# A change to a kernel

A Trainium2 kernel in Tile for eight cores. Each change is traced through the code before it is run; then its result is given, and at the end why.

## The inputs

From the reference program:

~~~python
D_MODEL = 1024
BATCH = 1
SEQ = 256
DEPTH = 2
N_MIXERS = 2
N_SSM_LAYERS = (DEPTH + 1) // 2
N_ATTN_LAYERS = DEPTH // 2
SSM_WIDTH = D_MODEL
SSM_GROUP = 16
SSM_GROUPS = SSM_WIDTH // SSM_GROUP
SSM_STATE = 64
DT_MIN = 1e-3
DT_MAX = 1e-1
HEAD_DIM = 128
N_HEADS = D_MODEL // HEAD_DIM
ATTN_WIDTH = N_HEADS * HEAD_DIM
ROT_DIM = HEAD_DIM // 4
ROPE_THETA = 500000.0
MOBA_BLOCK = 256
MOBA_TOPK = 3
Q_CHUNK = 128
NORM_EPS = 1e-6
kernel_name = "hybrid_s5_moba_interleaved"
~~~

The reference program's inputs, by name, type and shape, before any split over the cores:

~~~text
x: bfloat16 [1, 256, 1024]
norm_g: bfloat16 [2, 1024]
ssm_w_in: bfloat16 [1, 1024, 2048]
ssm_a_re: bfloat16 [1, 64, 64]
ssm_a_im: bfloat16 [1, 64, 64]
ssm_log_dt: bfloat16 [1, 64]
ssm_b_re: bfloat16 [1, 64, 64, 16]
ssm_b_im: bfloat16 [1, 64, 64, 16]
ssm_c_re: bfloat16 [1, 64, 16, 64]
ssm_c_im: bfloat16 [1, 64, 16, 64]
ssm_d: bfloat16 [1, 1024]
ssm_w_glu: bfloat16 [1, 1024, 1024]
ssm_b_glu: bfloat16 [1, 1024]
ssm_w_out: bfloat16 [1, 1024, 1024]
attn_w_in: bfloat16 [1, 1024, 4096]
attn_q_gain: bfloat16 [1, 128]
attn_k_gain: bfloat16 [1, 128]
attn_w_out: bfloat16 [1, 1024, 1024]
~~~

## The kernel

This version passes the check below.

~~~python
import math
from concourse import mybir
import concourse.bass as bass
A = mybir.AluOpType
AF = mybir.ActivationFunctionType
F32 = mybir.dt.float32
BF = mybir.dt.bfloat16
HF = mybir.dt.float16
I32 = mybir.dt.int32
X = mybir.AxisListType.X
EPS = 1e-6
MAGIC = 12582912.0
TWO_PI = 6.2831845
T = 4
NCH = 256 // T
HC = NCH // 2
NP = T + 1
def input_shard_spec():
    S = ("core_a", "core_b", "hbm")
    return {
        "x": (None, None, S),
        "norm_g": (None, S),
        "ssm_a_re": (None, S, None),
        "ssm_a_im": (None, S, None),
        "ssm_log_dt": (None, S),
        "ssm_b_re": (None, S, None, None),
        "ssm_b_im": (None, S, None, None),
        "ssm_c_re": (None, S, None, None),
        "ssm_c_im": (None, S, None, None),
        "ssm_d": (None, S),
        "ssm_w_glu": (None, None, S),
        "ssm_b_glu": (None, S),
        "ssm_w_out": (None, None, S),
        "attn_w_out": (None, None, S),
    }
def bc(ap, axis, shape):
    return ap.unsqueeze(axis).broadcast_to(shape)
def kernel(tc, ins, outs):
    nc = tc.nc
    V, S, G, PE, SY = nc.vector, nc.scalar, nc.gpsimd, nc.tensor, nc.sync
    out = outs[0]
    D = mybir.DependencyInfo(mybir.DependencyClass.Sync, mybir.DependencyReason.DATA)
    with tc.sbuf_pool(name="sb", bufs=1) as sb, tc.psum_pool(name="ps", bufs=1) as pp:
        def st(name, shape, dt=F32):
            return sb.tile(shape, dt, name=name)
        def pt(name, shape, tag, dt=F32):
            return pp.tile(shape, dt, name=name, tag="b%d" % tag)
        def ex(name, dt=HF):
            return [st(name + str(b), [128, 8, 128], dt) for b in range(2)]
        x_all, y_all, y2_all, h_all, o_all, f_all = ex("x_all"), ex("y_all"), ex("y2_all"), ex("h_all"), ex("o_all"), ex("f_all", BF)
        ssx_all = st("ssx_all", [128, 8, 2])
        ssh_all = [st("ssh_all%d" % b, [128, 8, 1]) for b in range(2)]
        shared = [t[:] for t in x_all + y_all + y2_all + h_all + o_all + f_all + ssh_all] + [ssx_all[:]]
        with tc.manual_schedule(), tc.collective(replica_groups=[list(range(8))], sems=15, shared_outs=shared) as cc:
            seq = [0]
            def gather(dst, src, repeat="R p f -> S p R f", sizes=None):
                n = seq[0]
                seq[0] += 1
                cc.remote_dma_broadcast_einops(dst, src, remote_sem=cc.sems[n], repeat=repeat, sizes=sizes)
                trig = cc.last_trigger
                cc.wait_inc(cc.sems[n], 16, acquire=[dst])
                return trig
            def gather_rows(dst, src):
                return gather(dst, src, "R (q k) f -> S (R q) k f", {"k": 8})
            def after(ins_, trg):
                tc.add_manual_dep(ins_.ins, trg.ins.name, D, reason="after send")
            def groups4(name):
                return ins[name][0].rearrange("(i g) p -> (g p) i", g=2)
            ldt, mk = st("ldt", [1, 8], BF), st("mk", [1, 2, 128], BF)
            x_nat = st("x_nat", [128, 2, 128], BF)
            ng = st("ng", [128, 2], BF)
            lib, lrb = st("lib", [128, 4], BF), st("lrb", [128, 4], BF)
            Bn = [st("Bn%d" % r, [128, 4, 16], BF) for r in range(2)]
            def load_b(eng, r):
                eng.dma_start(out=Bn[r][:], in_=ins["ssm_b_im" if r else "ssm_b_re"][0].rearrange("(i g) p c -> (g p) i c", g=2))
            S.preload_act_table_set("exp_and_others")
            SY.dma_start(out=ldt[:], in_=ins["ssm_log_dt"][:, :])
            SY.dma_start(out=lrb[:], in_=groups4("ssm_a_re"))
            SY.dma_start(out=lib[:], in_=groups4("ssm_a_im"))
            SY.dma_start(out=x_nat[:], in_=ins["x"][0].rearrange("(b p) n -> p b n", p=128))
            SY.dma_start(out=ng[:], in_=ins["norm_g"].rearrange("l p -> p l"))
            load_b(SY, 1)
            load_b(SY, 0)
            pid = SY.partition_id()
            spid = S.partition_id()
            w_u, w_z = ([st("w_%s%d" % (n, j), [128, 4, 128], BF) for j in range(2)] for n in "uz")
            wsrc = ins["ssm_w_in"][0].rearrange("(p k) (h n) -> p h k n", p=128, h=2)
            def load_win(t, h, j):
                e, n = (SY, pid) if h else (S, spid)
                return e.dma_start(out=t[j][:], in_=wsrc[:, h, 4 * j:4 * j + 4, bass.ds(n * 128, 128)])
            Cn = [st("Cn%d" % r, [128, 64], BF) for r in range(2)]
            wrm = st("wrm", [128, 512], BF)
            V.memset(wrm[:], 0.0)
            ident, idh = st("ident", [128, 128], BF), st("idh", [128, 128], HF)
            V.memset(ident[:], 1.0)
            rfi, pos, pcol = st("rfi", [128, 16]), st("pos", [128, 2]), st("pcol", [128, 2], I32)
            cst, rf = st("cst", [128, 16]), st("rf", [128, 16])
            V.memset(cst[:, 9:10], -math.log(2 * math.pi))
            V.memset(mk[:], 0.0)
            for g in range(2):
                V.memset(mk[:, g, 64 * g:64 * g + 64], 1.0)
            kmp, kmr = st("kmp", [128, NP]), st("kmr", [128, NCH])
            G.affine_select(out=ident[:], in_=ident[:], compare_op=A.is_equal, fill=0.0, base=0,
                            pattern=[[-1, 128]], channel_multiplier=1)
            G.iota(rfi[:], pattern=[[1, 16]], base=0, channel_multiplier=0, allow_small_or_imprecise_dtypes=True)
            G.iota(pos[:], pattern=[[128, 2]], base=0, channel_multiplier=1, allow_small_or_imprecise_dtypes=True)
            G.iota(kmp[:], pattern=[[1, NP]], base=0, channel_multiplier=0, allow_small_or_imprecise_dtypes=True)
            G.iota(kmr[:], pattern=[[T, NCH]], base=0, channel_multiplier=0, allow_small_or_imprecise_dtypes=True)
            G.iota(pcol[:, 0:1], pattern=[[0, 1]], base=0, channel_multiplier=1)
            for r, n in ((0, "ssm_c_re"), (1, "ssm_c_im")):
                G.dma_start(out=Cn[r][:], in_=ins[n][0].rearrange("g c p -> (g c) p"))
            S.activation(rf[:], rfi[:], AF.Exp, scale=-math.log(500000.0) / 16.0, bias=cst[:, 9:10])
            load_win(w_u, 0, 0)
            ra, rt = st("ra", [128, 2, 2, 16]), st("rt", [128, 2, 16])
            for b in range(2):
                S.activation(ra[:, 1, b], rf[:], AF.Copy, scale=pos[:, b:b + 1])
            V.memset(cst[:, 4:8], -0.5)
            V.memset(cst[:, 8:9], math.pi / 2)
            V.memset(cst[:, 10:11], EPS / 2)
            W = [st("W%d" % r, [128, T, 4, 2, 16], BF) for r in range(2)]
            tb = [st("tb%d" % b, [128, 2, 128], HF) for b in range(2)]
            cmask = st("cmask", [128, 128], BF)
            Vt = st("Vt", [128, T, 2, 4, 2, 16], BF)
            Kl = st("Kl", [128, T, 32], BF)
            MT = st("MT", [128, 2, 4, NCH])
            Q = [st("Q%d" % j, [128, 2, 4, NCH + 2], BF) for j in range(2)]
            mag = st("mag", [128, NP, 4])
            V.memset(Vt[:], 0.0)
            V.tensor_copy(idh[:], ident[:])
            for r in range(2):
                V.memset(W[r][:], 0.0)
            def warm(t, n):
                for _ in range(n):
                    PE.matmul(t[:], wrm[:, 0:128], wrm[:], start=True, stop=True)
            def bank(name, tag, n):
                t = pt(name, [128, 512], tag)
                warm(t, n)
                return t[:, 0:128]
            for j in range(2):
                V.memset(Q[j][:, :, :, 0:2], 0.0)
            pmask = st("pmask", [128, 2])
            V.tensor_scalar(pcol[:, 1:2], pcol[:, 0:1], 4, 1, op0=A.logical_shift_right, op1=A.bitwise_and)
            V.tensor_copy(pmask[:, 1:2], pcol[:, 1:2])
            V.tensor_scalar(pmask[:, 0:1], pmask[:, 1:2], -1.0, 1.0, op0=A.mult, op1=A.add)
            dt_, dtp, phi, t0, t1, den, rden, ivr, ivi = (st("sm%d" % j, [128, 4])[:] for j in range(9))
            u_ps = [pt("u_ps%d" % b, [128, 512], 4 + b) for b in range(2)]
            warm(u_ps[0], 2)
            xt_ps = pt("xt_ps", [128, 2, 128], 0, BF)
            dt_ps = pt("dt_ps", [128, 4], 1)
            xg = [st("xg%d" % b, [128, 128], HF) for b in range(2)]
            ssx = st("ssx", [128, 2])
            scr, scr2 = st("scr", [128, 128], BF), st("scr2", [128, 128], BF)
            for g in range(2):
                PE.matmul(dt_ps[:], mk[:, g], ldt[:].rearrange("o (i g) -> o g i", g=2)[:, g], start=(g == 0), stop=(g == 1))
            S.activation(dt_, dt_ps[:], AF.Exp)
            S.activation(dtp, dt_ps[:], AF.Exp, bias=cst[:, 9:10])
            load_win(w_u, 0, 1)
            db, bg = st("db", [128, 1], BF), st("bg", [128, 1], BF)
            SY.dma_start(out=db[:], in_=ins["ssm_d"].rearrange("l p -> p l"))
            SY.dma_start(out=bg[:], in_=ins["ssm_b_glu"].rearrange("l p -> p l"))
            warm(u_ps[0], 3)
            for b in range(2):
                PE.transpose(xt_ps[:, b], x_nat[:, b], ident[:])
            rs0, rs0b = st("rs0", [128, 4]), st("rs0b", [128, 2])
            angp, angpt = st("angp", [128, 2, NP, 4]), st("angpt", [128, NP, 4])
            angr, angrt = st("angr", [128, 2, 4, NCH]), st("angrt", [128, 4, NCH])
            abp, klr = st("abp", [128, 2, NP, 4]), st("klr", [128, NP, 4])
            rotb = st("rotb", [128, 3, 4, NCH], BF)
            rcs = st("rcs", [128, 2, 2, 16])
            shp = [128, NP, 4]
            V.tensor_tensor(klr[:], bc(lrb[:], 1, shp), bc(kmp[:], 2, shp), op=A.mult)
            V.tensor_tensor(den, lrb[:], lrb[:], op=A.mult)
            V.tensor_tensor(klr[:], klr[:], bc(dt_, 1, shp), op=A.mult)
            S.activation(mag[:], klr[:], AF.Exp)
            S.preload_act_table_set("trig_and_small")
            V.tensor_tensor(phi, lib[:], dtp, op=A.mult)
            V.tensor_tensor(t1, lib[:], lib[:], op=A.mult)
            V.tensor_tensor(angp[:, 1], bc(phi, 1, shp), bc(kmp[:], 2, shp), op=A.mult)
            V.tensor_scalar(t0, phi, MAGIC, MAGIC, op0=A.add, op1=A.subtract)
            V.tensor_tensor(den, den, t1, op=A.add)
            V.tensor_scalar(angpt[:], angp[:, 1], MAGIC, MAGIC, op0=A.add, op1=A.subtract)
            V.tensor_tensor(phi, phi, t0, op=A.subtract)
            G.tensor_tensor(angr[:, 1], bc(phi, 2, [128, 4, NCH]), bc(kmr[:], 1, [128, 4, NCH]), op=A.mult)
            for b, sc in enumerate((scr, scr2)):
                V.scalar_tensor_tensor(sc[:], x_nat[:, b], 1.0 / 1024, x_nat[:, b], op0=A.mult, op1=A.mult, accum_out=ssx[:, b:b + 1])
            ngf = st("ngf", [128, 1])
            G.tensor_copy(ngf[:], ng[:, 1:2])
            trig = gather(ssx_all[:], ssx[:])
            V.tensor_tensor(angp[:, 1], angp[:, 1], angpt[:], op=A.subtract)
            V.reciprocal(rden, den)
            V.tensor_scalar(rt[:], ra[:, 1], MAGIC, MAGIC, op0=A.add, op1=A.subtract)
            V.scalar_tensor_tensor(angp[:, 0], angp[:, 1], -1.0, angp[:, 1], op0=A.mult, op1=A.max)
            for b in range(2):
                V.tensor_scalar(xg[b][:], xt_ps[:, b], ng[:, 0:1], None, op0=A.mult)
            V.tensor_tensor(ivr, lrb[:], rden, op=A.mult)
            V.tensor_tensor(ivi, lib[:], rden, op=A.mult)
            V.tensor_tensor(ra[:, 1], ra[:, 1], rt[:], op=A.subtract)
            mgr, mgi = st("mgr", [128, NP, 4]), st("mgi", [128, NP, 4])
            V.tensor_tensor(mgr[:], mag[:], bc(ivr, 1, [128, NP, 4]), op=A.mult)
            V.tensor_tensor(mgi[:], mag[:], bc(ivi, 1, [128, NP, 4]), op=A.mult)
            gather_rows(x_all[0][:], xg[0][:])
            gather_rows(x_all[1][:], xg[1][:])
            for j in range(2):
                after(load_win(w_z, 1, j), trig)
            w_glu, w_out, w_ao = (st(n, [128, 8, 128], BF) for n in ("w_glu", "w_out", "w_ao"))
            w_at = [st("w_at%d" % q, [128, 8, 2, 128], BF) for q in range(2)]
            asrc = ins["attn_w_in"][0].rearrange("(p k) (q n) -> p q k n", p=128, q=4)
            def load_wat(q, k0=0, k1=8):
                return SY.dma_start(out=w_at[q // 2][:, k0:k1, q % 2], in_=asrc[:, q, k0:k1, bass.ds(pid * 128, 128)])
            SY.dma_start(out=w_glu[:], in_=ins["ssm_w_glu"][0].rearrange("(p k) n -> p k n", p=128))
            gb = st("gb", [128, 2, 128], BF)
            SY.dma_start(out=gb[:, 0], in_=ins["attn_q_gain"][:, :].broadcast_to([128, 128]))
            SY.dma_start(out=gb[:, 1], in_=ins["attn_k_gain"][:, :].broadcast_to([128, 128]))
            SY.dma_start(out=w_out[:], in_=ins["ssm_w_out"][0].rearrange("(p k) n -> p k n", p=128))
            load_wat(0)
            load_wat(1)
            load_wat(2)
            def sincos(dst, ang):
                S.activation(ang[:, 0], ang[:, 1], AF.Abs)
                S.activation(dst[:, 1], ang[:, 1], AF.Sin, scale=TWO_PI)
                S.activation(dst[:, 0], ang[:, 0], AF.Sin, scale=-TWO_PI, bias=cst[:, 8:9])
            S.activation(abp[:, 1], angp[:, 1], AF.Sin, scale=TWO_PI)
            S.activation(abp[:, 0], angp[:, 0], AF.Sin, scale=-TWO_PI, bias=cst[:, 8:9])
            f1, f2, sF = (st(n, [128, 2, NP, 4]) for n in ("f1", "f2", "sF"))
            Fk = [st("Fk%d" % r, [128, T, 4], BF) for r in range(2)]
            shF = [128, 2, NP, 4]
            V.tensor_tensor(f1[:], abp[:], bc(mgr[:], 1, shF), op=A.mult)
            V.tensor_tensor(f2[:], abp[:], bc(mgi[:], 1, shF), op=A.mult)
            V.tensor_reduce(rs0[:, 0:2], ssx_all[:].rearrange("p r b -> p b r"), axis=X, op=A.add)
            V.tensor_tensor(sF[:, 0], f1[:, 0], f2[:, 1], op=A.add)
            V.tensor_tensor(sF[:, 1], f1[:, 1], f2[:, 0], op=A.subtract)
            V.tensor_scalar(rs0b[:], rs0[:, 0:2], EPS, None, op0=A.add)
            G.tensor_tensor(rs0[:, 2:4], rs0b[:], cst[:, 4:6], op=A.pow)
            for r in range(2):
                V.tensor_tensor(Fk[r][:], sF[:, r, 1:], sF[:, r, 0:T], op=A.subtract)
            shW = [128, T, 4, 16]
            wt = [st("wt%d" % j, shW, BF) for j in range(4)]
            Bb = [bc(Bn[r][:], 1, shW) for r in range(2)]
            Fb = [bc(Fk[r][:], 3, shW) for r in range(2)]
            def wcomb(r, op):
                for g in range(2):
                    P0 = slice(64 * g, 64 * g + 64)
                    V.tensor_tensor(W[r][P0, :, :, g], wt[2 * r][P0], wt[2 * r + 1][P0], op=op)
            G.tensor_tensor(wt[2][:], Bb[1], Fb[0], op=A.mult)
            V.tensor_tensor(wt[0][:], Bb[0], Fb[0], op=A.mult)
            V.tensor_tensor(wt[1][:], Bb[1], Fb[1], op=A.mult)
            V.tensor_scalar(angrt[:], angr[:, 1], MAGIC, MAGIC, op0=A.add, op1=A.subtract)
            wcomb(0, A.subtract)
            V.tensor_tensor(wt[3][:], Bb[0], Fb[1], op=A.mult)
            wcomb(1, A.add)
            G.tensor_tensor(angr[:, 1], angr[:, 1], angrt[:], op=A.subtract)
            u_n = [st("u_n%d" % b, [128, 128], HF) for b in range(2)]
            uT = st("uT", [128, NCH, T], HF)
            W_ps = [pt("W_ps%d" % r, [128, T, 128], 2 + r, BF) for r in range(2)]
            Wt = [st("Wt%d" % r, [128, T, 128], BF) for r in range(2)]
            uT_ps = [pt("uT_ps%d" % b, [128, 128], 1 if b else 7, HF) for b in range(2)]
            def proj(b):
                for k in range(8):
                    PE.matmul(u_ps[b][:, 0:128], x_all[b][:, k], w_u[k // 4][:, k % 4], start=(k == 0), stop=(k == 7))
            def unorm(b):
                S.activation(u_n[b][:], u_ps[b][:, 0:128], AF.Copy, scale=rs0[:, 2 + b:3 + b])
            def utrans(b):
                PE.transpose(uT_ps[b][:], u_n[b][:], idh[:])
            def ucopy(b):
                S.copy(uT[:, HC * b:HC * b + HC].rearrange("p j t -> p (j t)"), uT_ps[b][:])
            def wtrans(r):
                for k in range(T):
                    PE.transpose(W_ps[r][:, k], W[r][:, k].rearrange("p i g c -> p (i g c)"), ident[:])
            Cm = [st("Cm%d" % r, [128, 2, 64], BF) for r in range(2)]
            C_ps = pt("C_ps", [128, 2, 4, 2, 16], 6, BF)
            Cc = [st("Cc%d" % r, [128, 4, 16], BF) for r in range(3)]
            def cmask2(r):
                for g in range(2):
                    S.activation(Cm[r][:, g], Cn[r][:], AF.Copy, scale=pmask[:, g:g + 1])
            cmask2(0)
            cmask2(1)
            xg2 = st("xg2", [128, 2, 128])
            S.activation(xg2[:], xt_ps[:], AF.Copy, scale=ngf[:])
            warm(u_ps[0], 8)
            proj(0)
            unorm(0)
            for r in range(2):
                PE.transpose(C_ps[:, r].rearrange("p i g c -> p (i g c)"), Cm[r][:].rearrange("p g q -> p (g q)"), ident[:])
            for r in range(2):
                for g in range(2):
                    P0 = slice(64 * g, 64 * g + 64)
                    S.copy(Cc[r][P0], C_ps[P0, r, :, g])
            for g in range(2):
                P0 = slice(64 * g, 64 * g + 64)
                S.activation(Cc[2][P0], C_ps[P0, 0, :, g], AF.Copy, scale=-1.0)
            proj(1)
            unorm(1)
            utrans(0)
            wtrans(0)
            utrans(1)
            wtrans(1)
            ucopy(0)
            sincos(rcs, ra)
            ucopy(1)
            sincos(rotb, angr)
            V.tensor_tensor(abp[:], abp[:], bc(mag[:], 1, [128, 2, NP, 4]), op=A.mult)
            V.tensor_copy(Wt[0][:], W_ps[0][:])
            V.tensor_copy(Wt[1][:], W_ps[1][:])
            shV = [128, T, 4, 16]
            vt = [st("vt%d" % j, shV, BF) for j in range(4)]
            Ab = [bc(abp[:, r, 1:], 3, shV) for r in range(2)]
            Cb = [bc(Cc[r][:], 1, shV) for r in range(3)]
            dbf, dd, hb, zh = st("dbf", [128, 1]), st("dd", [128, 128], BF), st("hb", [128, 1]), st("zh", [128, 2])
            G.tensor_copy(dbf[:], db[:])
            G.tensor_scalar(zh[:], rs0[:, 2:4], 0.5, None, op0=A.mult)
            G.tensor_scalar(hb[:], bg[:], 0.5, None, op0=A.mult)
            for r in (1, 0):
                E = G if r else V
                E.tensor_tensor(vt[2 * r][:], Cb[r], Ab[0], op=A.mult)
                E.tensor_tensor(vt[2 * r + 1][:], Cb[1 + r], Ab[1], op=A.mult)
                for g in range(2):
                    P0 = slice(64 * g, 64 * g + 64)
                    G.tensor_tensor(Vt[P0, :, r, :, g], vt[3 if r else 0][P0], vt[2 if r else 1][P0], op=A.subtract)
            Xp = [pt("Xp%d" % i, [128, 2, NCH], (0, 4, 5, 2)[i]) for i in range(4)]
            for r in range(2):
                for t in range(T):
                    for i in range(4):
                        R = slice(32 * i, 32 * i + 32)
                        PE.matmul(Xp[i][:, r], Wt[r][R, T - 1 - t], uT[R, :, t], start=(t == 0), stop=(t == T - 1),
                                  tile_position=(32 * i, 0))
            Pt = [st("Pt%d" % r, [128, 4, NCH], BF) for r in range(2)]
            rr = st("rr", [128, 2, 2, 4, NCH], BF)
            Xs = st("Xs", [128, 2, 2, NCH], BF)
            for i in range(2):
                S.copy(Xs[:, :, i], Xp[i][:])
            for n, src, o in ((1, Xp[3][:], 3), (1, Xp[2][:], 2), (2, Xs[:].rearrange("p r i j -> p r (i j)"), 0)):
                shp = [128, 2, 2, n * NCH]
                V.tensor_tensor(rr[:, :, :, o:o + n].rearrange("p c r i j -> p c r (i j)"), bc(src, 1, shp),
                                bc(rotb[:, 0:2, o:o + n].rearrange("p c i j -> p c (i j)"), 2, shp), op=A.mult)
            S.copy(MT[:], mag[:, T].unsqueeze(1).unsqueeze(3).broadcast_to([128, 2, 4, NCH]))
            C0 = st("C0", [128, 2, 4, 2, 16], BF)
            S.copy(C0[:, 0], C_ps[:, 0])
            S.activation(C0[:, 1], C_ps[:, 1], AF.Copy, scale=-1.0)
            S.activation(rotb[:, 2], angr[:, 1], AF.Sin, scale=-TWO_PI)
            V.memset(MT[:, :, :, 0:1], 0.0)
            V.tensor_tensor(Pt[0][:], rr[:, 0, 0], rr[:, 1, 1], op=A.add)
            V.tensor_tensor(Pt[1][:], rr[:, 0, 1], rr[:, 1, 0], op=A.subtract)
            Rs = [st("Rs%d" % r, [128, 4, NCH], BF) for r in range(2)]
            for r in range(2):
                V.tensor_tensor_scan(Rs[r][:].rearrange("p i j -> p (i j)"), MT[:, r].rearrange("p i j -> p (i j)"),
                                     Pt[r][:].rearrange("p i j -> p (i j)"), initial=0.0, op0=A.mult, op1=A.add)
            for r in range(2):
                V.tensor_tensor(Q[0][:, r, :, 2:], Rs[r][:], rotb[:, 0], op=A.mult)
                V.tensor_tensor(Q[1][:, r, :, 2:], Rs[r][:], rotb[:, 1 + r], op=A.mult)
            z_ps = [pt("z_ps%d" % b, [128, 128], 7 if b else 1) for b in range(2)]
            zt, sz = ([st(n + str(b), [128, 128], d) for b in range(2)] for n, d in (("zt", F32), ("sz", HF)))
            for b in range(2):
                for k in range(8):
                    PE.matmul(z_ps[b][:], x_all[b][:, k], w_z[k // 4][:, k % 4], start=(k == 0), stop=(k == 7))
            K_ps = pt("K_ps", [128, T, 32], 6)
            for i in range(4):
                R = slice(32 * i, 32 * i + 32)
                for k in range(T):
                    for r in range(2):
                        PE.matmul(K_ps[R, k], W[r][:, k, i].rearrange("p g c -> p (g c)"), C0[:, r, i].rearrange("p g c -> p (g c)"),
                                  start=(r == 0), stop=(r == 1), tile_position=(0, 32 * i))
            S.activation(dd[:], ident[:], AF.Copy, scale=dbf[:])
            S.copy(Kl[:], K_ps[:])
            S.preload_act_table_set("gelu_apprx_tanh_and_others")
            for b in range(2):
                G.memset(tb[b][:], 0.0)
            G.memset(cmask[:], 0.0)
            G.affine_select(out=cmask[:], in_=cmask[:], compare_op=A.is_ge, fill=-1e30, base=0,
                            pattern=[[-1, 128]], channel_multiplier=1)
            y_ps = [bank("y_ps%d" % b, 3 + b, (1 - b) * 3).rearrange("p (j t) -> p j t", t=T) for b in range(2)]
            for b in range(2):
                S.activation(zt[b][:], z_ps[b][:], AF.Tanh, scale=zh[:, b:b + 1])
            yT = [st("yT%d" % b, [128, 128], HF) for b in range(2)]
            for b in range(2):
                J = slice(HC * b, HC * b + HC)
                PE.matmul(y_ps[b][:], dd[:], uT[:, J], start=True, stop=False)
                for k in range(T):
                    for i in range(4):
                        R = slice(32 * i, 32 * i + 32)
                        PE.matmul(y_ps[b][R, :, k:T], Kl[R, k], uT[R, J, 0:T - k], start=False, stop=False,
                                  tile_position=(32 * i, 32 * i))
            for n, (r, q) in enumerate(((0, Q[0][:, 0]), (1, Q[1][:, 0]), (1, Q[0][:, 1]), (0, Q[1][:, 1]))):
                for b in range(2):
                    for t in range(T):
                        for i in range(4):
                            R = slice(32 * i, 32 * i + 32)
                            PE.matmul(y_ps[b][R, :, t], Vt[:, t, r, i].rearrange("p g c -> p (g c)"),
                                      q[:, i, 1 + HC * b:1 + HC * b + HC],
                                      start=False, stop=(n == 3 and t == T - 1), tile_position=(0, 32 * i))
            for b in range(2):
                act = S.activation(yT[b][:], y_ps[b][:].rearrange("p j t -> p (j t)"), AF.Gelu_apprx_tanh)
                gather_rows(y_all[b][:], yT[b][:])
            after(load_wat(3, 0, 4), act)
            ctab, stab = st("ctab", [128, 2, 2, 128]), st("stab", [128, 2, 2, 2, 16])
            for b in range(2):
                for h in range(2):
                    shp = [128, 2, 16]
                    G.tensor_tensor(ctab[:, b, :, 16 * h:16 * h + 16], gb[:, :, 16 * h:16 * h + 16], bc(rcs[:, 0, b], 1, shp), op=A.mult)
                    G.tensor_tensor(stab[:, b, :, h], gb[:, :, 16 - 16 * h:32 - 16 * h], bc(rcs[:, 1, b], 1, shp), op=A.mult)
            G.tensor_scalar(stab[:, :, :, 0], stab[:, :, :, 0], -1.0, None, op0=A.mult)
            for b in range(2):
                G.tensor_copy(ctab[:, b, :, 32:], gb[:, :, 32:])
            sT_ps = pt("sT_ps", [128, 2, 128], 2, HF)
            szT = st("szT", [128, 2, 128], HF)
            wz = [st("wz%d" % b, [128, 128]) for b in range(2)]
            for b in range(2):
                V.tensor_scalar(zt[b][:], zt[b][:], 1.0, rs0[:, 2 + b:3 + b], op0=A.add, op1=A.mult)
                V.tensor_tensor(sz[b][:], z_ps[b][:], zt[b][:], op=A.mult)
                PE.transpose(sT_ps[:, b], sz[b][:], idh[:])
            S.activation(szT[:], sT_ps[:], AF.Copy, scale=0.25)
            for b in range(2):
                V.tensor_tensor(wz[b][:], yT[b][:], szT[:, b], op=A.mult)
            g_ps = [bank("g_ps%d" % b, 5 * b, (1 - b) * 3) for b in range(2)]
            th, y2 = ([st(n + str(b), [128, 128], d) for b in range(2)] for n, d in (("th", F32), ("y2", HF)))
            for b in range(2):
                for k in range(8):
                    PE.matmul(g_ps[b][:], w_glu[:, k], y_all[b][:, k], start=(k == 0), stop=(k == 7))
                act = S.activation(th[b][:], g_ps[b][:], AF.Tanh, scale=0.5, bias=hb[:])
                V.scalar_tensor_tensor(y2[b][:], th[b][:], 1.0, wz[b][:], op0=A.add, op1=A.mult)
                gather_rows(y2_all[b][:], y2[b][:])
            after(load_wat(3, 4, 8), act)
            S.preload_act_table_set("exp_and_others")
            h_ps = [bank("h_ps%d" % b, 6 - 4 * b, (1 - b) * 5) for b in range(2)]
            hn_ps = [pt("hn_ps%d" % b, [128, 128], 3 + b) for b in range(2)]
            hg = [st("hg%d" % b, [128, 128], HF) for b in range(2)]
            h_nat = [st("h_nat%d" % b, [128, 128]) for b in range(2)]
            ssh = [st("ssh%d" % b, [128, 1]) for b in range(2)]
            def hT(b):
                for k in range(8):
                    PE.matmul(h_ps[b][:], w_out[:, k], y2_all[b][:, k], start=(k == 0), stop=(k == 7))
                V.scalar_tensor_tensor(hg[b][:], h_ps[b][:], ng[:, 1:2], xg2[:, b], op0=A.mult, op1=A.add)
                gather_rows(h_all[b][:], hg[b][:])
            def hN(b):
                for k in range(8):
                    PE.matmul(hn_ps[b][:], y2_all[b][:, k], w_out[:, k], start=(k == 0), stop=(k == 7))
            def hS(b):
                V.tensor_tensor(h_nat[b][:], hn_ps[b][:], x_nat[:, b], op=A.add)
                S.activation(scr[:], h_nat[b][:], AF.Square, accum_out=ssh[b][:])
                gather(ssh_all[b][:], ssh[b][:])
            hT(0)
            hN(0)
            hS(0)
            hT(1)
            hN(1)
            hS(1)
            def two(name, shape, dt=F32):
                return [st(name + str(b), shape, dt) for b in range(2)]
            k_ps = [pt("k_ps%d" % b, [128, 128], (1, 0)[b]) for b in range(2)]
            q_ps = [pt("q_ps%d" % b, [128, 128], (7, 5)[b]) for b in range(2)]
            vz_ps = [[None, None], [None, None]]
            mx, nm, lsum, rl, rv = (two(n, [128, 1]) for n in ("mx", "nm", "lsum", "rl", "rv"))
            pin, pw = st("pin", [128, 6]), st("pw", [128, 6])
            def col(t, j):
                return t[:, j:j + 1]
            rq, rk, hf = ([col(pw, j) for j in js] for js in ((2, 4), (0, 3), (1, 5)))
            m4 = [col(pin, 1), col(pin, 5)]
            ss = st("ss", [128, 6])
            ms = two("ms", [128, 8])
            sqs = [two("sqs%d" % b, [128, 128], BF) for b in range(2)]
            raw, dg = two("raw", [128, 2, 128], HF), two("dg", [128, 128], HF)
            qkT = two("qkT", [128, 2, 128], HF)
            vn, zt2, zu2, sz2 = two("vn", [128, 128], HF), two("zt2", [128, 128]), two("zu2", [128, 128]), two("sz2", [128, 128], HF)
            p = two("p", [128, 256], HF)
            szT2 = two("szT2", [128, 128], HF)
            pT = two("pT", [128, 2, 128], HF)
            oz = two("oz", [128, 128], HF)
            fin = two("fin", [128, 128], BF)
            s_ps = [None, None]
            def mmk(b):
                for k in range(8):
                    PE.matmul(k_ps[b][:], h_all[b][:, k], w_at[0][:, k, 1], start=(k == 0), stop=(k == 7))
            def mmq(b):
                for k in range(8):
                    PE.matmul(q_ps[b][:], h_all[b][:, k], w_at[0][:, k, 0], start=(k == 0), stop=(k == 7))
            def mmv(b, j, k0=0, k1=8):
                for k in range(k0, k1):
                    PE.matmul(vz_ps[b][j][:], h_all[b][:, k], w_at[1][:, k, j], start=(k == 0), stop=(k == 7))
            def stats(b):
                S.activation(ms[b][:], ssh_all[b][:, :, 0], AF.Identity, scale=1.0 / 256, bias=cst[:, 10:11], accum_out=m4[b])
            def square(b, j):
                c = (2, 4)[b] if j == 0 else (0, 3)[b]
                return S.activation(sqs[b][j][:], (k_ps if j else q_ps)[b][:], AF.Square, accum_out=col(ss, c))
            def norm(b, j):
                c = (2, 4)[b] if j == 0 else (0, 3)[b]
                V.scalar_tensor_tensor(col(pin, c), m4[b], 32 * EPS, col(ss, c), op0=A.mult, op1=A.add)
            def powers(j):
                G.tensor_tensor(pw[:, j:j + 2], pin[:, j:j + 2], cst[:, 4:6], op=A.pow)
            def rope(b, j, parts=(0, 1)):
                src = (k_ps if j else q_ps)[b]
                if 0 in parts:
                    V.tensor_tensor(raw[b][:, j], src[:], ctab[:, b, j], op=A.mult)
                if 1 in parts:
                    V.tensor_tensor(tb[b][:, j, 0:32].rearrange("p (h e) -> p h e", h=2), src[:, 0:32].rearrange("p (h e) -> p h e", h=2)[:, ::-1], stab[:, b, j], op=A.mult)
            def kdiag(b):
                V.tensor_scalar(dg[b][:], idh[:], rk[b], 128.0 ** 0.5, op0=A.mult, op1=A.mult)
            def trans(b, j):
                t = pt("t_ps%d%d" % (b, j), [128, 128], 3 + j)
                m = dg[b] if j else idh
                PE.matmul(t[:], raw[b][:, j], m[:], start=True, stop=False)
                PE.matmul(t[:], tb[b][:, j], m[:], start=False, stop=True)
                S.copy(qkT[b][:, j], t[:])
            def vgate(b):
                S.activation(vn[b][:], vz_ps[b][0][:], AF.Copy, scale=rv[b][:])
            def rvs(b):
                G.tensor_scalar(rv[b][:], hf[b], 2.0, None, op0=A.mult)
            def zgate(b):
                S.activation(zt2[b][:], vz_ps[b][1][:], AF.Tanh, scale=hf[b])
                G.tensor_scalar(zu2[b][:], zt2[b][:], 1.0, hf[b], op0=A.add, op1=A.mult)
            def recl(b):
                V.reciprocal(rl[b][:], lsum[b][:])
            def ztrans(b):
                if b:
                    V.tensor_scalar(dg[0][:], idh[:], rl[b][:], None, op0=A.mult)
                else:
                    V.scalar_tensor_tensor(sz2[b][:], zu2[b][:], rl[b][:], vz_ps[b][1][:], op0=A.mult, op1=A.mult)
            def ztrans2(b):
                zT_ps[b] = pt("zT_ps%d" % b, [128, 128], (6, 2)[b], F32 if b else HF)
                if b:
                    PE.matmul(zT_ps[b][:], sz2[b][:], dg[0][:], start=True, stop=True)
                else:
                    PE.transpose(zT_ps[b][:], sz2[b][:], idh[:])
                (S.copy if b else V.tensor_copy)(szT2[b][:], zT_ps[b][:])
            def scores(b):
                n = 128 * (b + 1)
                s_ps[b] = pt("s_ps%d" % b, [128, 256], 1 - b)
                if b:
                    PE.matmul(s_ps[b][:, 0:128], qkT[b][:, 0], qkT[0][:, 1], start=True, stop=True)
                PE.matmul(s_ps[b][:, n - 128:n], ident[:], cmask[:], start=True, stop=False)
                PE.matmul(s_ps[b][:, n - 128:n], qkT[b][:, 0], qkT[b][:, 1], start=False, stop=True)
                V.tensor_reduce(mx[b][:], s_ps[b][:, 0:n], axis=X, op=A.max)
            def rownm(b):
                V.tensor_scalar(nm[b][:], mx[b][:], rq[b], -1.0, op0=A.mult, op1=A.mult)
            def expo(b):
                n = 128 * (b + 1)
                S.activation(p[b][:, 0:n], s_ps[b][:, 0:n], AF.Exp, scale=rq[b], bias=nm[b][:], accum_out=lsum[b][:])
            def soft(b):
                pT_ps = pt("pT_ps%d" % b, [128, 2, 128], 3 + b, HF)
                for kb in range(b + 1):
                    PE.transpose(pT_ps[:, kb], p[b][:, 128 * kb:128 * kb + 128], idh[:])
                if b:
                    S.copy(pT[b][:], pT_ps[:])
                else:
                    V.tensor_copy(pT[b][:, 0:1], pT_ps[:, 0:1])
            o_ps, zT_ps = [None, None], [None, None]
            def outbank(b, n):
                o_ps[b] = bank("o_ps%d" % b, (7, 5)[b], n)
            def outmm(b):
                for kb in range(b + 1):
                    PE.matmul(o_ps[b][:], vn[kb][:], pT[b][:, kb], start=(kb == 0), stop=(kb == b))
            def outgate(b):
                V.tensor_tensor(oz[b][:], o_ps[b][:], szT2[b][:], op=A.mult)
                gather_rows(o_all[b][:], oz[b][:])
            mmk(0)
            stats(0)
            square(0, 1)
            mmq(0)
            norm(0, 1)
            powers(0)
            rope(0, 1)
            square(0, 0)
            mmk(1)
            norm(0, 0)
            stats(1)
            act = square(1, 1)
            after(SY.dma_start(out=w_ao[:], in_=ins["attn_w_out"][0].rearrange("(p k) n -> p k n", p=128)), act)
            mmq(1)
            rope(0, 0)
            rope(1, 1, (0,))
            norm(1, 1)
            powers(2)
            square(1, 0)
            rope(1, 1, (1,))
            kdiag(0)
            rvs(0)
            vz_ps[0][1] = pt("z_ps20", [128, 128], 6)
            mmv(0, 1)
            rope(1, 0)
            norm(1, 0)
            powers(4)
            kdiag(1)
            trans(0, 0)
            trans(0, 1)
            vz_ps[1][1] = pt("z_ps21", [128, 128], 2)
            mmv(1, 1, 0, 4)
            trans(1, 0)
            scores(0)
            rownm(0)
            trans(1, 1)
            zgate(0)
            mmv(1, 1, 4, 8)
            scores(1)
            expo(0)
            zgate(1)
            rvs(1)
            recl(0)
            rownm(1)
            vz_ps[0][0] = pt("v_ps20", [128, 128], 7)
            mmv(0, 0)
            vgate(0)
            expo(1)
            ztrans(0)
            soft(0)
            vz_ps[1][0] = pt("v_ps21", [128, 128], 5)
            mmv(1, 0)
            V.tensor_tensor(sz2[1][:], vz_ps[1][1][:], zu2[1][:], op=A.mult)
            vgate(1)
            ztrans2(0)
            outbank(0, 0)
            outmm(0)
            soft(1)
            recl(1)
            ztrans(1)
            outgate(0)
            outbank(1, 1)
            ztrans2(1)
            outmm(1)
            outgate(1)
            for b in range(2):
                f_ps = bank("f_ps%d" % b, 1 - b, (3, 1)[b])
                for k in range(8):
                    PE.matmul(f_ps[:], o_all[b][:, k], w_ao[:, k], start=(k == 0), stop=(k == 7))
                V.tensor_tensor(fin[b][:], f_ps[:], h_nat[b][:], op=A.add)
                gather(f_all[b][:], fin[b][:])
                SY.dma_start(out=out[0, 128 * b:128 * b + 128, :], in_=f_all[b][:].rearrange("p r n -> p (r n)"))
~~~

## The check

Each version is built for the chip and then run in the instruction-level simulator with its race detector on. The run must end, and the outputs must be finite and agree with the reference within bounds. A version can fail by a data race, a semaphore race, a deadlock, NaN or inf, wrong values, a read of memory that it has not written, or a refusal by the build. The simulator fills memory that was never written with NaN and refuses most reads of bytes that still belong to an earlier tile. Tile gives a tile its slot at its first write; tiles of one tag take their slots in the order in which the code first writes them, while other ready work may be reordered; a deadlock over slots is found when the kernel is built.

## Change 1, to the kernel above

~~~diff
--- before.py
+++ after.py
@@ -155,9 +155,6 @@
             S.activation(dt_, dt_ps[:], AF.Exp)
             S.activation(dtp, dt_ps[:], AF.Exp, bias=cst[:, 9:10])
             load_win(w_u, 0, 1)
-            db, bg = st("db", [128, 1], BF), st("bg", [128, 1], BF)
-            SY.dma_start(out=db[:], in_=ins["ssm_d"].rearrange("l p -> p l"))
-            SY.dma_start(out=bg[:], in_=ins["ssm_b_glu"].rearrange("l p -> p l"))
             warm(u_ps[0], 3)
             for b in range(2):
                 PE.transpose(xt_ps[:, b], x_nat[:, b], ident[:])
@@ -180,21 +177,19 @@
             V.tensor_tensor(den, den, t1, op=A.add)
             V.tensor_scalar(angpt[:], angp[:, 1], MAGIC, MAGIC, op0=A.add, op1=A.subtract)
             V.tensor_tensor(phi, phi, t0, op=A.subtract)
-            G.tensor_tensor(angr[:, 1], bc(phi, 2, [128, 4, NCH]), bc(kmr[:], 1, [128, 4, NCH]), op=A.mult)
             for b, sc in enumerate((scr, scr2)):
                 V.scalar_tensor_tensor(sc[:], x_nat[:, b], 1.0 / 1024, x_nat[:, b], op0=A.mult, op1=A.mult, accum_out=ssx[:, b:b + 1])
             ngf = st("ngf", [128, 1])
             G.tensor_copy(ngf[:], ng[:, 1:2])
             trig = gather(ssx_all[:], ssx[:])
+            G.tensor_tensor(angr[:, 1], bc(phi, 2, [128, 4, NCH]), bc(kmr[:], 1, [128, 4, NCH]), op=A.mult)
             V.tensor_tensor(angp[:, 1], angp[:, 1], angpt[:], op=A.subtract)
             V.reciprocal(rden, den)
-            V.tensor_scalar(rt[:], ra[:, 1], MAGIC, MAGIC, op0=A.add, op1=A.subtract)
             V.scalar_tensor_tensor(angp[:, 0], angp[:, 1], -1.0, angp[:, 1], op0=A.mult, op1=A.max)
             for b in range(2):
                 V.tensor_scalar(xg[b][:], xt_ps[:, b], ng[:, 0:1], None, op0=A.mult)
             V.tensor_tensor(ivr, lrb[:], rden, op=A.mult)
             V.tensor_tensor(ivi, lib[:], rden, op=A.mult)
-            V.tensor_tensor(ra[:, 1], ra[:, 1], rt[:], op=A.subtract)
             mgr, mgi = st("mgr", [128, NP, 4]), st("mgi", [128, NP, 4])
             V.tensor_tensor(mgr[:], mag[:], bc(ivr, 1, [128, NP, 4]), op=A.mult)
             V.tensor_tensor(mgi[:], mag[:], bc(ivi, 1, [128, NP, 4]), op=A.mult)
@@ -202,6 +197,9 @@
             gather_rows(x_all[1][:], xg[1][:])
             for j in range(2):
                 after(load_win(w_z, 1, j), trig)
+            db, bg = st("db", [128, 1], BF), st("bg", [128, 1], BF)
+            SY.dma_start(out=db[:], in_=ins["ssm_d"].rearrange("l p -> p l"))
+            SY.dma_start(out=bg[:], in_=ins["ssm_b_glu"].rearrange("l p -> p l"))
             w_glu, w_out, w_ao = (st(n, [128, 8, 128], BF) for n in ("w_glu", "w_out", "w_ao"))
             w_at = [st("w_at%d" % q, [128, 8, 2, 128], BF) for q in range(2)]
             asrc = ins["attn_w_in"][0].rearrange("(p k) (q n) -> p q k n", p=128, q=4)
@@ -224,6 +222,7 @@
             f1, f2, sF = (st(n, [128, 2, NP, 4]) for n in ("f1", "f2", "sF"))
             Fk = [st("Fk%d" % r, [128, T, 4], BF) for r in range(2)]
             shF = [128, 2, NP, 4]
+            G.tensor_scalar(angrt[:], angr[:, 1], MAGIC, MAGIC, op0=A.add, op1=A.subtract)
             V.tensor_tensor(f1[:], abp[:], bc(mgr[:], 1, shF), op=A.mult)
             V.tensor_tensor(f2[:], abp[:], bc(mgi[:], 1, shF), op=A.mult)
             V.tensor_reduce(rs0[:, 0:2], ssx_all[:].rearrange("p r b -> p b r"), axis=X, op=A.add)
@@ -244,11 +243,12 @@
             G.tensor_tensor(wt[2][:], Bb[1], Fb[0], op=A.mult)
             V.tensor_tensor(wt[0][:], Bb[0], Fb[0], op=A.mult)
             V.tensor_tensor(wt[1][:], Bb[1], Fb[1], op=A.mult)
-            V.tensor_scalar(angrt[:], angr[:, 1], MAGIC, MAGIC, op0=A.add, op1=A.subtract)
+            V.tensor_tensor(wt[3][:], Bb[0], Fb[1], op=A.mult)
             wcomb(0, A.subtract)
-            V.tensor_tensor(wt[3][:], Bb[0], Fb[1], op=A.mult)
             wcomb(1, A.add)
             G.tensor_tensor(angr[:, 1], angr[:, 1], angrt[:], op=A.subtract)
+            G.tensor_scalar(rt[:], ra[:, 1], MAGIC, MAGIC, op0=A.add, op1=A.subtract)
+            G.tensor_tensor(ra[:, 1], ra[:, 1], rt[:], op=A.subtract)
             u_n = [st("u_n%d" % b, [128, 128], HF) for b in range(2)]
             uT = st("uT", [128, NCH, T], HF)
             W_ps = [pt("W_ps%d" % r, [128, T, 128], 2 + r, BF) for r in range(2)]
@@ -276,11 +276,14 @@
             cmask2(1)
             xg2 = st("xg2", [128, 2, 128])
             S.activation(xg2[:], xt_ps[:], AF.Copy, scale=ngf[:])
+            S.copy(MT[:], mag[:, T].unsqueeze(1).unsqueeze(3).broadcast_to([128, 2, 4, NCH]))
             warm(u_ps[0], 8)
             proj(0)
             unorm(0)
             for r in range(2):
                 PE.transpose(C_ps[:, r].rearrange("p i g c -> p (i g c)"), Cm[r][:].rearrange("p g q -> p (g q)"), ident[:])
+            proj(1)
+            unorm(1)
             for r in range(2):
                 for g in range(2):
                     P0 = slice(64 * g, 64 * g + 64)
@@ -288,17 +291,15 @@
             for g in range(2):
                 P0 = slice(64 * g, 64 * g + 64)
                 S.activation(Cc[2][P0], C_ps[P0, 0, :, g], AF.Copy, scale=-1.0)
-            proj(1)
-            unorm(1)
             utrans(0)
+            utrans(1)
             wtrans(0)
-            utrans(1)
             wtrans(1)
             ucopy(0)
-            sincos(rcs, ra)
             ucopy(1)
             sincos(rotb, angr)
             V.tensor_tensor(abp[:], abp[:], bc(mag[:], 1, [128, 2, NP, 4]), op=A.mult)
+            V.memset(MT[:, :, :, 0:1], 0.0)
             V.tensor_copy(Wt[0][:], W_ps[0][:])
             V.tensor_copy(Wt[1][:], W_ps[1][:])
             shV = [128, T, 4, 16]
@@ -306,16 +307,17 @@
             Ab = [bc(abp[:, r, 1:], 3, shV) for r in range(2)]
             Cb = [bc(Cc[r][:], 1, shV) for r in range(3)]
             dbf, dd, hb, zh = st("dbf", [128, 1]), st("dd", [128, 128], BF), st("hb", [128, 1]), st("zh", [128, 2])
-            G.tensor_copy(dbf[:], db[:])
-            G.tensor_scalar(zh[:], rs0[:, 2:4], 0.5, None, op0=A.mult)
-            G.tensor_scalar(hb[:], bg[:], 0.5, None, op0=A.mult)
             for r in (1, 0):
                 E = G if r else V
                 E.tensor_tensor(vt[2 * r][:], Cb[r], Ab[0], op=A.mult)
                 E.tensor_tensor(vt[2 * r + 1][:], Cb[1 + r], Ab[1], op=A.mult)
+                if r:
+                    G.tensor_copy(dbf[:], db[:])
                 for g in range(2):
                     P0 = slice(64 * g, 64 * g + 64)
                     G.tensor_tensor(Vt[P0, :, r, :, g], vt[3 if r else 0][P0], vt[2 if r else 1][P0], op=A.subtract)
+            G.tensor_scalar(zh[:], rs0[:, 2:4], 0.5, None, op0=A.mult)
+            G.tensor_scalar(hb[:], bg[:], 0.5, None, op0=A.mult)
             Xp = [pt("Xp%d" % i, [128, 2, NCH], (0, 4, 5, 2)[i]) for i in range(4)]
             for r in range(2):
                 for t in range(T):
@@ -332,21 +334,13 @@
                 shp = [128, 2, 2, n * NCH]
                 V.tensor_tensor(rr[:, :, :, o:o + n].rearrange("p c r i j -> p c r (i j)"), bc(src, 1, shp),
                                 bc(rotb[:, 0:2, o:o + n].rearrange("p c i j -> p c (i j)"), 2, shp), op=A.mult)
-            S.copy(MT[:], mag[:, T].unsqueeze(1).unsqueeze(3).broadcast_to([128, 2, 4, NCH]))
             C0 = st("C0", [128, 2, 4, 2, 16], BF)
             S.copy(C0[:, 0], C_ps[:, 0])
             S.activation(C0[:, 1], C_ps[:, 1], AF.Copy, scale=-1.0)
-            S.activation(rotb[:, 2], angr[:, 1], AF.Sin, scale=-TWO_PI)
-            V.memset(MT[:, :, :, 0:1], 0.0)
+            S.activation(dd[:], ident[:], AF.Copy, scale=dbf[:])
             V.tensor_tensor(Pt[0][:], rr[:, 0, 0], rr[:, 1, 1], op=A.add)
             V.tensor_tensor(Pt[1][:], rr[:, 0, 1], rr[:, 1, 0], op=A.subtract)
             Rs = [st("Rs%d" % r, [128, 4, NCH], BF) for r in range(2)]
-            for r in range(2):
-                V.tensor_tensor_scan(Rs[r][:].rearrange("p i j -> p (i j)"), MT[:, r].rearrange("p i j -> p (i j)"),
-                                     Pt[r][:].rearrange("p i j -> p (i j)"), initial=0.0, op0=A.mult, op1=A.add)
-            for r in range(2):
-                V.tensor_tensor(Q[0][:, r, :, 2:], Rs[r][:], rotb[:, 0], op=A.mult)
-                V.tensor_tensor(Q[1][:, r, :, 2:], Rs[r][:], rotb[:, 1 + r], op=A.mult)
             z_ps = [pt("z_ps%d" % b, [128, 128], 7 if b else 1) for b in range(2)]
             zt, sz = ([st(n + str(b), [128, 128], d) for b in range(2)] for n, d in (("zt", F32), ("sz", HF)))
             for b in range(2):
@@ -359,14 +353,21 @@
                     for r in range(2):
                         PE.matmul(K_ps[R, k], W[r][:, k, i].rearrange("p g c -> p (g c)"), C0[:, r, i].rearrange("p g c -> p (g c)"),
                                   start=(r == 0), stop=(r == 1), tile_position=(0, 32 * i))
-            S.activation(dd[:], ident[:], AF.Copy, scale=dbf[:])
+            sincos(rcs, ra)
             S.copy(Kl[:], K_ps[:])
+            S.activation(rotb[:, 2], angr[:, 1], AF.Sin, scale=-TWO_PI)
             S.preload_act_table_set("gelu_apprx_tanh_and_others")
             for b in range(2):
                 G.memset(tb[b][:], 0.0)
             G.memset(cmask[:], 0.0)
             G.affine_select(out=cmask[:], in_=cmask[:], compare_op=A.is_ge, fill=-1e30, base=0,
                             pattern=[[-1, 128]], channel_multiplier=1)
+            for r in range(2):
+                V.tensor_tensor_scan(Rs[r][:].rearrange("p i j -> p (i j)"), MT[:, r].rearrange("p i j -> p (i j)"),
+                                     Pt[r][:].rearrange("p i j -> p (i j)"), initial=0.0, op0=A.mult, op1=A.add)
+            for r in range(2):
+                V.tensor_tensor(Q[0][:, r, :, 2:], Rs[r][:], rotb[:, 0], op=A.mult)
+                V.tensor_tensor(Q[1][:, r, :, 2:], Rs[r][:], rotb[:, 1 + r], op=A.mult)
             y_ps = [bank("y_ps%d" % b, 3 + b, (1 - b) * 3).rearrange("p (j t) -> p j t", t=T) for b in range(2)]
             for b in range(2):
                 S.activation(zt[b][:], z_ps[b][:], AF.Tanh, scale=zh[:, b:b + 1])
~~~

### Trace

1. Hunks in order.
 - `db`/`bg` tiles and their two SY loads leave the place after `load_win(w_u, 0, 1)`.
 - G's `angr[:, 1]` product moves behind the `ssx` gather. V's two `rt`/`ra` range-reduction operations go.
 - The `db`/`bg` loads return after the `w_z` loads.
 - `angrt` moves from V to G, before `f1`. `wt[3]` goes ahead of `wcomb(0)`. `rt`/`ra` reduction reappears on G.
 - `MT` copy rises ahead of `warm(u_ps[0], 8)`. `proj(1)`, `unorm(1)` precede the `Cc` copies. `utrans(1)` precedes `wtrans(0)`. `sincos(rcs, ra)` leaves. The `MT` memset rises.
 - `dbf` copy enters the r=1 pass; `zh`, `hb` follow the loop.
 - `dd` rises, and `rotb[:, 2]` moves after `Kl`. The scans and `Q` products move behind the `cmask` code. `sincos(rcs, ra)` lands before `Kl`.

2. Late `db`, `bg`: does any reader precede the load? The readers are `G.tensor_copy(dbf[:], db[:])` and the `hb` scaling, both much later in the code, so the names exist and Tile orders each on its DMA. The loads queue on SY behind `after(load_win(w_z, 1, j), trig)`. That trigger needs `ssx`, which V computes from `x_nat`, loaded earlier on SY. Nothing before the trigger needs `db`, so no ring forms.

3. `angr` chain on G: product, then `angrt`, then subtraction, with the magic constants in the same order. `phi` is final after V's `phi - t0`, which stands above the product. `angr[:, 1]` has 4×64 elements per partition; `angrt` is [128, 4, 64], so shapes match. Is a two-operation `tensor_scalar` legal on G? The kernel has `G.tensor_scalar(zu2[b][:], ..., op0=A.add, op1=A.mult)`. All operands are SBUF fp32, and the Trainium skill's GPSIMD reference says the ordinary elementwise path computes in fp32, which is what the magic rounding needs.

4. Could Pool instructions in a row read stale bytes? Each operation reads and writes the same partition, so the same core serves producer and consumer; Tile tracks the dependency besides.

5. `ra`: S writes `ra[:, 1, b]` near the start. G then forms `rt` and subtracts, both printed before `sincos(rcs, ra)`. The sincos then reads reduced angles, and `rcs` is read only by `ctab`/`stab` after the y gathers. Is the table right? `trig_and_small` was preloaded, and `gelu_apprx_tanh_and_others` is loaded only after the `rcs` sincos, `Kl` and `rotb[:, 2]`. All three Sin uses stay in the trig set.

6. `MT`: `mag` is written by S's Exp and never rewritten; the `abp` product only reads it. The copy fills 2×4×64, V's memset then zeroes column 0 of each segment, and the scans follow both. A reversed pair would spoil the segment starts, but copy stands above memset in the code and the write overlap orders them.

7. `wt[3]` is read first by `wcomb(1)`; `wcomb(0)` uses `wt[0]`, `wt[1]`. No overwrite.

8. PE and PSUM. `proj(0)` fills tag 4, C_ps tag 6, `proj(1)` tag 5. `uT_ps[0]` takes tag 7, `uT_ps[1]` tag 1 after `dt_ps` was read by both Exps. W_ps take 2 and 3. First-write order within every tag is unchanged: tag 1 dt, uT, z; tag 6 C, K; tag 2 W, Xp3; tag 4 u, Xp1, y.

9. Cross-engine ring in this stretch? S waits in `unorm(1)` for `proj(1)`, which needs `x_all[1]` and `w_u` only. The `Cc` copies follow, then `ucopy`. PE's `utrans(1)` needs `u_n[1]`; `wtrans` needs W from V, and V needs G's `wt[2]`. G needs `Fk` from V, printed before. No step points forward.

10. K stage: PE's K_ps needs `C0` on S, printed before. S issues `dd` after `C0`; `dd` needs `dbf`, produced by G in the r=1 pass after products whose `Cc` is ready. `C_ps` keeps its last read (`C0`) ahead of K_ps's first write.

11. Scans and `Q`: `Pt`, `MT`, `Rs`, `rotb[:, 0:3]` all have writers printed above, including `rotb[:, 2]` for `Q[1][:, 1]`. The y matmuls reading Q come later. First trip r=0 uses `rotb[:, 1]`, last r=1 uses `rotb[:, 2]`, as before. The y banks, tags 3 and 4, need W_ps1 and Xp1 released; `Wt[1]` and `Xs` reads stand earlier.

12. `zh`, `hb` precede the Tanh users; `rs0[:, 2:4]` is long written.

13. Weighing: no fault was met. The riskiest new access is the late `sincos(rcs, ra)`, closed by the G subtraction above it and the gelu preload below it. The forecast is a pass.

Verdict before the run: it passes the check (chance of passing: 91 in 100).

### Result

The version passed the check.

## Why change 1 passed

A near version read memory that it had not written, or went out of bounds:

~~~text
concourse.bass_interp.WorkerFailure: Worker process crashed during simulation: 1 (exit code 1), 2 (exit code 1), 3 (exit code 1), 4 (exit code 1), 5 (exit code 1), 6 (exit code 1), 7 (exit code 1), 8 (exit code 1)
Worker 1 raised RuntimeError: Attempt to read data for sbuf tensor rotb_238 (id: 81) accessed memory that's uninitialized
(The other workers' errors are in this exception's `raised`, and on stderr.)
~~~

From that version to this one:

~~~diff
--- before.py
+++ after.py
@@ -342,10 +342,4 @@
             V.tensor_tensor(Pt[1][:], rr[:, 0, 1], rr[:, 1, 0], op=A.subtract)
             Rs = [st("Rs%d" % r, [128, 4, NCH], BF) for r in range(2)]
-            for r in range(2):
-                V.tensor_tensor_scan(Rs[r][:].rearrange("p i j -> p (i j)"), MT[:, r].rearrange("p i j -> p (i j)"),
-                                     Pt[r][:].rearrange("p i j -> p (i j)"), initial=0.0, op0=A.mult, op1=A.add)
-            for r in range(2):
-                V.tensor_tensor(Q[0][:, r, :, 2:], Rs[r][:], rotb[:, 0], op=A.mult)
-                V.tensor_tensor(Q[1][:, r, :, 2:], Rs[r][:], rotb[:, 1 + r], op=A.mult)
             z_ps = [pt("z_ps%d" % b, [128, 128], 7 if b else 1) for b in range(2)]
             zt, sz = ([st(n + str(b), [128, 128], d) for b in range(2)] for n, d in (("zt", F32), ("sz", HF)))
@@ -369,4 +363,10 @@
             G.affine_select(out=cmask[:], in_=cmask[:], compare_op=A.is_ge, fill=-1e30, base=0,
                             pattern=[[-1, 128]], channel_multiplier=1)
+            for r in range(2):
+                V.tensor_tensor_scan(Rs[r][:].rearrange("p i j -> p (i j)"), MT[:, r].rearrange("p i j -> p (i j)"),
+                                     Pt[r][:].rearrange("p i j -> p (i j)"), initial=0.0, op0=A.mult, op1=A.add)
+            for r in range(2):
+                V.tensor_tensor(Q[0][:, r, :, 2:], Rs[r][:], rotb[:, 0], op=A.mult)
+                V.tensor_tensor(Q[1][:, r, :, 2:], Rs[r][:], rotb[:, 1 + r], op=A.mult)
             y_ps = [bank("y_ps%d" % b, 3 + b, (1 - b) * 3).rearrange("p (j t) -> p j t", t=T) for b in range(2)]
             for b in range(2):
~~~

The easiest place to break was the moved `S.activation(rotb[:, 2], angr[:, 1], AF.Sin, scale=-TWO_PI)`. It is the only writer of `rotb[:, 2]`, because `sincos(rotb, angr)` fills indices 0 and 1 only. Its reader is `V.tensor_tensor(Q[1][:, r, :, 2:], Rs[r][:], rotb[:, 1 + r], op=A.mult)` on the trip r=1.

The change moves the writer below `S.copy(Kl[:], K_ps[:])`. It also moves the scans and the `Q` products behind the `cmask` code, which is further down, so the writer still comes first in the code and Tile orders the read after it.

The near version differs only in those lines: its scans and `Q` products stayed right after `Rs`, above the writer. Dependencies come from the accesses traced in code order, so that read had no earlier write to wait for. The message names it: "sbuf tensor rotb_238 ... accessed memory that's uninitialized". It does not name the instruction; the `Q[1]` product at r=1 is the likely reader, since it alone reads index 2. In the kernel before the change, the writer stood above the `Q` products.

The rule comes from the code and the message: a reader must stand below the first writer of its bytes.

On a chip. No chip run of this version is shown, and a pass in the simulator leaves that open.

The trace in hindsight. The forecast was right. Step 11 decided it, naming `rotb[:, 2]` as the operand of the last trip and its writer as printed above; step 13 ranked the late `sincos(rcs, ra)` riskier, but the near version failed on `rotb`.

Step 4 is false in "the same core serves producer and consumer": the Pool writes `vt[2]` and `vt[3]` from partition 0 and reads them for `Vt` at g=1 from partition 64, so core 4 writes partitions 64 to 79 and core 0 reads them. It holds for the `angr` and `ra` chains, which start at 0.

Step 5 is false in "All three Sin uses": seven Sin activations in four groups are issued, `abp`, `rotb`, `rcs` and `rotb[:, 2]`. All stand between the trig and gelu preloads.

The pass settles the slot-order and ring doubts of steps 8 and 9 for the simulator.

To carry over. When a change moves the only writer of one slice of a tile later, find every reader of that slice, working out loop indices such as `1 + r`, and check that each reader still stands below the writer.
